# A change to a kernel

A Trainium2 kernel in raw Bass. Each change is traced through the code before it is run; then its result is given, and at the end why.

## The inputs

From the reference program:

~~~python
D_MODEL = 2048
BATCH = 1
SEQ = 256
DEPTH = 1
S5_WIDTH = D_MODEL // 2
S5_GROUP = 16
S5_GROUPS = S5_WIDTH // S5_GROUP
S5_STATE = 64
S5_DT_MIN = 0.001
S5_DT_MAX = 0.1
DN_HEADS = 8
DN_DK = 128
DN_DV = 128
DN_QK_WIDTH = DN_HEADS * DN_DK
DN_V_WIDTH = DN_HEADS * DN_DV
DN_CONV = 4
DN_CHUNK = 64
DN_DT_MIN = 0.001
DN_DT_MAX = 0.1
FFN_DIM = 5632
FFN_CONV = 3
NORM_EPS = 1e-6
OFF_U = S5_WIDTH
OFF_QKV = OFF_U + 2 * DN_QK_WIDTH + DN_V_WIDTH
OFF_Z = OFF_QKV + DN_V_WIDTH
OFF_BETA = OFF_Z + DN_HEADS
OFF_ALPHA = OFF_BETA + DN_HEADS
OFF_GS = OFF_ALPHA + D_MODEL
N_IN = OFF_GS + D_MODEL
SPLITS = [OFF_U, OFF_QKV, OFF_Z, OFF_BETA, OFF_ALPHA, OFF_GS]
GRID_W = 64
CTX_LEN = 256
D_MIX = D_MODEL
D_ATTN = D_MIX // 2
D_RWKV = D_MIX - D_ATTN
HEAD_DIM = 64
N_HEADS_A = D_ATTN // HEAD_DIM
N_KV_HEADS = 4
GQA_GROUP = N_HEADS_A // N_KV_HEADS
WINDOW = 128
BLOCK = 128
BAND = BLOCK + 2 * WINDOW
ROPE_BASE = 10000.0
RWKV_HEAD = 64
N_HEADS_R = D_RWKV // RWKV_HEAD
def setup_inputs(seed=0):
    out = dict(first_inputs(seed))
    for name, value in second_inputs(seed + 1).items():
        if name != "x":
            out[name + "_2"] = value
    return out
def setup_inputs(seed=0):
    import zlib
    import numpy as np
    out = dict(_drawn_inputs(seed))
    spreads = {}
    factors = {'mix_norm_w': 4.271,
     's5_log_dt': 38.352,
     's5_a_re': 64.0,
     's5_a_im': 38.128,
     's5_b_re': 52.584,
     's5_b_im': 54.912,
     's5_c_re': 53.32,
     's5_c_im': 53.736,
     'dn_norm_w': 8.0,
     'ffn_norm_w': 3.855,
     'final_norm_w': 2.742,
     'ada_b_2': 2.781,
     'norm1_g_2': 5.249,
     'norm2_g_2': 26.113,
     'attn_sink_2': 8.0,
     'w_up_2': 13.557,
     'k_k_2': 200.0,
     'k_a_2': 5.173,
     'lnx_g_2': 172.43,
     'lnx_b_2': 200.0,
     'w0_2': 3.664}
    for name, (base, spread) in spreads.items():
        noise = np.random.default_rng([zlib.crc32(name.encode()), seed]).standard_normal(out[name].shape)
        drawn = base * np.exp(spread * noise) if base else spread * noise
        out[name] = jnp.asarray(drawn.astype(out[name].dtype))
    for name, factor in factors.items():
        out[name] = (out[name] * factor).astype(out[name].dtype)
    return out
~~~

## The kernel

This version passes the check below. Parts that the changes do not touch are left out, as marked.

~~~python
import concourse.bass as bass
from concourse import mybir
from contextlib import ExitStack
import numpy as np
F32 = mybir.dt.float32
F32R = mybir.dt.float32r
U32 = mybir.dt.uint32
ALU = mybir.AluOpType
ACT = mybir.ActivationFunctionType
AX = mybir.AxisListType
ds = bass.ds
P = 128
T = 256
# ... lines 14 to 33 left out
    def did(self, name):
        assert self.names[self.k % len(self.names)] == name, (self.names[self.k % len(self.names)], name)
        self.k += 1
        return self.sem
    def at(self, i, name):
        return self.sem, i * len(self.names) + (self.names.index(name) + 1)
    def before(self, i, bodies=1):
# ... lines 41 to 44 left out
for _n, _c in PHASES:
# ... lines 46 to 50 left out
TURN0, _t = {}, 0
for _n, _c in PHASES:
# ... lines 53 to 61 left out
for _n, _c in PARAMS:
# ... lines 63 to 65 left out
def program(nc, d):
    ctx = ExitStack()
    with ctx:
        base = (nc.sbuf_base + 63) // 64 * 64
        def sb(name, shape, offset, dt=F32):
            return nc.alloc_sbuf_tensor_at(name, [P] + list(shape), dt, offset=base + int(offset * KB))
        def sem(name):
            return ctx.enter_context(nc.semaphore(name))
        def steps(name, names):
            return Steps(sem(name), names.split())
# ... lines 76 to 80 left out
        ident = sb("ident", [P], 83.5)
# ... lines 82 to 96 left out
        def pcol(name, n=0, width=1):
            return par[:, COL[name] + n:COL[name] + n + width]
# ... lines 99 to 104 left out
        ada_row, ada_row_d, ada_row_t = sb("ada_row", [512], TMP + 6), sb("ada_row_d", [512], H0 + 17.25), sb("ada_row_t", [512], 60)
# ... lines 106 to 159 left out
        po = [ctx.enter_context(nc.psum_tensor(f"po{n}", [P, 512], F32)) for n in range(4)]
        pa = [ctx.enter_context(nc.psum_tensor(f"pa{n}", [P, 512], F32)) for n in range(4)]
# ... lines 162 to 191 left out
        def split_hi(act, rnd, k, width=PW, ring=4):
# ... lines 193 to 197 left out
            act.activation(w_hi[:, k % 4, 0:width], raw[:, k // 2 % ring, (k % 2) * PW:(k % 2) * PW + width],
                           ACT.Copy).then_inc(hi_ready, 1)
# ... lines 200 to 205 left out
        def products(pe, rnd, k, tiles, bank, act_hi, act_lo, first, last, turn=None, split=None):
            if turn is not None:
                pe.wait_ge(free[bank], turn)
# ... lines 209 to 276 left out
        def split_quarter_act(act, q, out_hi, n, shift=None, h=hf):
            act.wait_ge(*nb_v.at(n, HQ[q]))
            if shift is None:
                last = act.activation(out_hi[:, 4 * q:4 * q + 4, :], h[:, 4 * q:4 * q + 4, :], ACT.Copy)
            else:
                for t in range(4 * q, 4 * q + 4):
                    last = act.activation(out_hi[:, t, :], h[:, t, :], ACT.Identity, bias=shift(t))
            last.then_inc(sa.did(f"hi{q}"), 1)
        def split_quarter_dve(dve, m, q, out_lo, out_hi, shift=None, h=hf):
            s = slice(4 * q, 4 * q + 4)
# ... lines 287 to 300 left out
        def split_act(act, m, out_hi, n, shift=None):
            for q in range(4):
                act.wait_ge(*nv.at(n, ("h0", "h1", "h2", "h")[q]))
                if shift is None:
                    act.activation(out_hi[:, 4 * q:4 * q + 4, :], hf[:, 4 * q:4 * q + 4, :], ACT.Copy)\
                       .then_inc(sa.did(f"hi{q}"), 1)
                else:
                    for t in range(4 * q, 4 * q + 4):
                        last = act.activation(out_hi[:, t, :], hf[:, t, :], ACT.Identity, bias=shift(t))
# ... lines 310 to 316 left out
            eng.sem_inc(settled, 1)
        def quarters(bank):
# ... lines 319 to 325 stand in the diff
        ATT_FIRST = 4 * (ADA_S5 + ADA_DN)
        def ada_slot(m):
# ... lines 328 to 331 left out
        ada_used, ada_copied, ada_cols, ada_read = sem("ada_used"), sem("ada_copied"), sem("ada_cols"), sem("ada_read")
# ... lines 333 to 338 left out
        s5cv = steps("s5_coef_dve", "p1 p2 done")
# ... lines 340 to 347 left out
        unv = steps("unit_dve", q_names(["zero one hot s0 s1 eps rec"] + [f"mul{p}" for p in range(8)]))
# ... lines 349 to 352 left out
        dnv = steps("dn_v", q_names(["df kb el qg kg kd em at aqm aq init"]
                                    + [f"ur{c} st{c}" for c in range(NCH)] + ["var"]))
        dnp = steps("dn_p", q_names(["eg be gc kt kk kq vt"] + [f"ks{c} vn{c} o{c} st{c}" for c in range(NCH)] + ["sum"]))
# ... lines 356 to 377 left out
        def ada_chunk(pe, m, bank):
            c = m % 4
            w, landed, times = ada_slot(m)
            pe.wait_ge(landed, times * 16)
            for t in range(4):
                mm = pe.matmul(bank[32 * t:32 * t + 2, :], cve[:, 4 * c + t, :], w[:, t * 512:t * 512 + 512],
                               start=c == 0, stop=c == 3)
            mm.then_inc(ada_used, 1)
        def ada_columns(pe, b, row, out):
            pe.wait_ge(ada_copied, b + 1)
            for s in range(4):
                mm = pe.matmul(out[:, 2 * s:2 * s + 2], row[:, s * P:s * P + P], ada_sel[:], start=True, stop=True)
            mm.then_inc(ada_cols, 1)
        def ada_act(act, b, row, bank):
            act.wait_ge(ada_used, b * 4 + 4)
            if b:
                act.wait_ge(ada_cols, b)
            act.activation(row[:], bank[:], ACT.Copy).then_inc(ada_copied, 1)
        def ada_dve(dve, b, out):
            dve.wait_ge(ada_cols, b + 1)
            m = out[:, 0:8].rearrange("p (n s) -> p n s", s=2)
            last = dve.tensor_tensor(mod[:, 4 * b:4 * b + 4], m[:, :, 0], pcol("ada_b", 4 * b, 4), ALU.add)
            if b < 8:
                last = dve.tensor_tensor(modc[:, 4 * b:4 * b + 4], m[:, :, 1], pcol("ada_b", 4 * b, 4), ALU.add)
            last.then_inc(ada_read, 1)
        def ada_sel_dve(dve, link):
            link(dve.tensor_tensor(ada_sel[:], ident[:, 0:2], ident[:, 32:34], ALU.add))
            link(dve.tensor_tensor(ada_sel[:], ada_sel[:], ident[:, 64:66], ALU.add))
            dve.tensor_tensor(ada_sel[:], ada_sel[:], ident[:, 96:98], ALU.add).then_inc(ada_sel_set, 1)
# ... lines 407 to 436 left out
        def s5_coef_act(act):
            act.activation(s_w[:, 0, :], pcol("log_dt", 0, 32), ACT.Exp).then_inc(s5ca.did("dt"), 1)
            for _ in range(3):
                yield
            act.wait_ge(*s5cv.at(0, "p1"))
            act.activation(s_w[:, 2, :], s_w[:, 1, :], ACT.Exp).then_inc(s5ca.did("mag"), 1)
            act.wait_ge(*s5cv.at(0, "p2"))
            act.activation(s_w[:, 6, :], s_w[:, 3, :], ACT.Sin).then_inc(s5ca.did("sin"), 1)
            act.activation(s_w[:, 7, :], s_w[:, 3, :], ACT.Sin, scale=0.5).then_inc(s5ca.did("half"), 1)
            yield
        def s5_coef_dve(dve, link):
# ... lines 448 to 451 left out
            dve.tensor_tensor(w(1), lr, w(0), ALU.mult).then_inc(s5cv.did("p1"), 1)
# ... lines 453 to 457 left out
            dve.tensor_scalar(w(3), w(3), PI_IN, -PI_IN, ALU.min, ALU.max).then_inc(s5cv.did("p2"), 1)
# ... lines 459 to 484 left out
        for _b in range(ADA_S5):
# ... lines 486 to 501 left out
        def gate_out(act, n):
            act.wait_ge(used, (ROUND0["w_in"] + 10) * 8 + 2 * n + 2)
            act.activation(gates[:, n, :], gate_bank(n), ACT.Copy).then_inc(free[n % 4], 1)
# ... lines 505 to 508 left out
        def s5_act(act):
            def turns(n):
# ... lines 511 to 513 left out
                act.activation(s_fr[:, n % 2, :], s_io[:], ACT.Copy, scale=th, bias=MAGIC).then_inc(s5r.did("f0"), 1)
                act.wait_ge(*s5r.at(n, "f0"))
                act.activation(s_fr[:, n % 2, :], s_fr[:, n % 2, :], ACT.Copy, bias=-MAGIC).then_inc(s5r.did("f1"), 1)
# ... lines 517 to 525 left out
            def trig(n):
# ... lines 527 to 530 left out
                act.activation(s_sin[:, b, 0, :], s_fr[:, b, :], ACT.Sin, scale=2 * PI_IN).then_inc(s5g.did("sp"), 1)
                act.activation(s_sin[:, b, 1, :], s_fr[:, b, :], ACT.Sin, scale=-2 * PI_IN).then_inc(s5g.did("sn"), 1)
                if n:
                    act.wait_ge(*s5g.at(n - 1, "cos"))
                act.activation(s_hs[:], s_fr[:, b, :], ACT.Sin, scale=PI_IN).then_inc(s5g.did("hs"), 1)
                act.wait_ge(*s5g.at(n, "hs"))
                act.activation(s_hs[:], s_hs[:], ACT.Square).then_inc(s5g.did("sq"), 1)
            def cosine(n):
# ... lines 539 to 541 left out
                act.activation(s_cos[:, n % 2, :], s_hs[:], ACT.Copy, scale=-2.0, bias=1.0).then_inc(s5g.did("cos"), 1)
# ... lines 543 to 642 left out
        def s5_pe(pe):
# ... lines 644 to 661 left out
            def columns(b):
                if b >= 2:
                    pe.wait_ge(ada_read, b - 1)
                ada_columns(pe, b, ada_row, ada_out(b))
            gate = pieces(pe, "w_in", 8, 10, h_hi, h_lo, 16, gate_bank, three_banks("w_in", 10))
            for n in range(S5_N):
# ... lines 668 to 674 left out
                for m in ADA_AT[n]:
                    if m % 4 == 0 and m:
                        pe.wait_ge(ada_copied, m // 4)
# ... lines 678 to 726 left out
        def unit_dve(dve):
# ... lines 728 to 731 left out
            dve.tensor_copy(n_hot[S], ident[S, 0:16].unsqueeze(2).broadcast_to([16, 16, P])).then_inc(unv.did("hot"), 1)
            yield
            dve.tensor_reduce(n_s[S], ident[S, 0:8], AX.X, ALU.add).then_inc(unv.did("s0"), 1)
            dve.wait_ge(*unv.at(0, "s0"))
            dve.tensor_scalar(n_s[S], n_s[S], float(P) - 1.0, 1.0, ALU.mult, ALU.add).then_inc(unv.did("s1"), 1)
# ... lines 737 to 741 left out
            dve.wait_ge(*unv.at(0, "s1"))
# ... lines 743 to 757 left out
        def rows_act(act):
# ... lines 759 to 763 left out
            act.activation(d_g[H8, 1, :], d_g[H8, 1, :], ACT.Exp).then_inc(rwa.did("exp"), 1)
            act.wait_ge(*rwa.at(0, "exp"))
            act.activation(d_g[H8, 1, :], d_g[H8, 1, :], ACT.Ln, bias=1.0).then_inc(rwa.did("ln"), 1)
            act.activation(d_ea[H8], pcol("a_log")[H8], ACT.Exp).then_inc(rwa.did("ea"), 1)
# ... lines 768 to 770 left out
            act.activation(d_rows[H8, 1, :], d_rows[H8, 0, :], ACT.Exp).then_inc(rwa.did("egc"), 1)
            act.wait_ge(*rwv.at(0, "kdec"))
            act.activation(d_g[H8, 0, :], d_g[H8, 0, :], ACT.Exp).then_inc(rwa.did("kdec"), 1)
# ... lines 774 to 780 left out
        def rows_dve(dve, link):
            g0, g1 = d_g[H8, 0, :], d_g[H8, 1, :]
# ... lines 783 to 790 left out
            dve.tensor_tensor(g1, g1, g0, ALU.min).then_inc(rwv.did("neg"), 1)
# ... lines 792 to 795 left out
            dve.tensor_scalar(g1, g1, d_ea[H8], -1.0, ALU.mult, ALU.mult).then_inc(rwv.did("g"), 1)
# ... lines 797 to 846 left out
        def invert_dve(dve, n, sets, masks):
            for by_pe, by_dve, (i_a, i_t, i_tt, i_p), b, want in sets:
                dve.tensor_tensor(i_tt, i_a, over(masks[:, 0:1, :], i_p), ALU.mult).then_inc(by_dve, 1)
            for by_pe, by_dve, (i_a, i_t, i_tt, i_p), b, want in sets:
                dve.wait_ge(by_dve, n * 17 + 1)
                dve.tensor_tensor(i_tt, i_tt, over(ident[:].unsqueeze(1), i_p), ALU.add).then_inc(by_dve, 1)
# ... lines 853 to 881 left out
        def narrow(bank, first=0):
# ... lines 883 to 943 left out
        def tok(c):
            return c // 2, slice(C * (c % 2), C * (c % 2) + C)
        DN_TURNS = 27
        DN_SPAN = 4 * DN_TURNS
# ... lines 948 to 958 stand in the diff
            yield
            act.wait_ge(*dnv.at(i, "df"))
            act.activation(d_e1[:], d_e1[:], ACT.Exp).then_inc(dna.did("e1"), 1)
# ... lines 962 to 965 left out
            for a in range(2):
                for t in range(2):
                    m = a * 2 + t
                    last = act.activation(d_bv[:, m, :], pa[3][:, m * P:m * P + P], ACT.Copy,
                                          scale=d_cols[:, t, 1, 2 * i + a:2 * i + a + 1])
# ... lines 971 to 977 left out
            for c in range(NCH):
# ... lines 979 to 981 left out
                act.activation(d_vn[r], pa[1][r, 0:2 * P].rearrange("p (a n) -> p a n", a=2), ACT.Copy)\
# ... lines 983 to 986 left out
            act.wait_ge(*dnp.at(i, f"st{NCH - 1}"))
            b2 = pa[2][:].rearrange("p (a t) -> p a t", a=2)
            act.activation(d_qg[:], b2, ACT.Square).then_inc(dna.did("sq"), 1)
            act.activation(d_o[:], b2, ACT.Copy).then_inc(dna.did("o"), 1)
# ... lines 991 to 1008 left out
        def dn_dve(dve, i):
# ... lines 1010 to 1022 left out
            dve.tensor_tensor(d_kb[:], b2(2), k, ALU.mult).then_inc(dnv.did("kb"), 1)
# ... lines 1024 to 1026 left out
            dve.wait_ge(*dnv.at(i, "kb"))
# ... lines 1028 to 1040 left out
            dve.tensor_tensor(i_a[:], b4(0), i_a[:], ALU.mult).then_inc(dnv.did("at"), 1)
# ... lines 1042 to 1048 left out
            for c in range(NCH):
# ... lines 1050 to 1058 left out
                dve.wait_ge(*dnp.at(i, f"st{c}"))
# ... lines 1060 to 1062 left out
                last.then_inc(dnv.did(f"st{c}"), 1)
# ... lines 1064 to 1067 left out
        def dn_pe(pe, i):
# ... lines 1069 to 1086 left out
            pe.wait_ge(*dnv.at(i, "kb"))
# ... lines 1088 to 1098 left out
            for c in range(NCH):
                t, r = tok(c)
                cols = slice(c * C, c * C + C)
                if c:
                    pe.wait_ge(*dnv.at(i, f"st{c - 1}"))
# ... lines 1104 to 1113 left out
                for a in range(2):
                    o = slice(a * T + c * C, a * T + c * C + C)
# ... lines 1116 to 1120 left out
                mm.then_inc(dnp.did(f"st{c}"), 1)
# ... lines 1122 to 1127 left out
        def dn_glu_act(act):
            for i in range(4):
                dn = dn_act(act, i)
                for t in range(DN_TURNS):
# ... lines 1132 to 1134 left out
                    if t >= 6 and t % 6 == 0:
                        k = t // 3 - 1
                        act.wait_ge(used, glu_round(i) * 8 + k + 1)
# ... lines 1138 to 1146 stand in the diff
                for t in range(DN_TURNS):
                    next(dn)
                    if t < 24 and t % 3 == 2:
                        split_lo(dve, glu_round(i), t // 3 + LOOK, ring=2)
                    if t >= 7 and t % 6 == 1:
# ... lines 1152 to 1154 left out
                        dve.tensor_tensor(gsg[:, 1, :], glu_bank(i * 8 + k - 1), gsg[:, 0, :], ALU.mult)\
                           .then_inc(free[(k - 1) % 4], 1)
                        dve.wait_ge(*freed("glu", i, 8, k - 1))
# ... lines 1158 to 1166 stand in the diff
            glu = pieces(pe, "glu", 4, 0, ys_hi, ys_lo, 8, glu_bank, three_banks("glu", 0))
            for i in range(4):
                dn = dn_pe(pe, i)
                for t in range(DN_TURNS):
                    next(dn)
                    late = 0 if i else 2
                    if i == 0 and t == late:
# ... lines 1174 to 1186 stand in the diff
        T2 = 2 * T
        zkv = sb("zkv", [16, T2], A0 + 32)
        zk, zv = zkv[:, 0:8, :], zkv[:, 8:16, :]
# ... lines 1190 to 1195 left out
        AT = A0 + 78.25
        t_cos = sb("t_cos", [T], AT)
        t_sin = sb("t_sin", [T], AT + 1)
# ... lines 1199 to 1205 stand in the diff
        t_pt = sb("t_pt", [4, 4, P], A0 + 16)
        def pair(name, shape, offset, size):
            return [sb(f"{name}{e}", shape, offset + e * size) for e in range(2)]
# ... lines 1209 to 1214 left out
        j_a = {x: pair(f"j_a_{x}", [4, C], A0 + 16 + 2 * n, 1) for n, x in enumerate("cl")}
        j_inv = {x: pair(f"j_inv_{x}", [4, C], A0 + 20 + 2 * n, 1) for n, x in enumerate("cl")}
# ... lines 1217 to 1228 left out
        k_rst, k_rows, k_gt = (sb(n, [T], R4 + o) for o, n in enumerate(("k_rst", "k_rows", "k_gt")))
# ... lines 1230 to 1241 left out
        xc_in = sem("xc_in")
        att_in, rwk_in = sem("att_in"), sem("rwk_in")
        k_up_in, k_gate_in = sem("k_up_in"), sem("k_gate_in")
# ... lines 1245 to 1253 stand in the diff
            out = []
            for s in range(NCH):
                for n in per_chunk(s, x == "l" and s == NCH - 1, x == "c" and s == 0):
# ... lines 1257 to 1260 left out
        pre_p = {x: steps(f"pre_p_{x}", "s0 s1 a0 a1 vt bk0 bk1 hd0 hd1 im0 im1 nt0 nt1 nv0 nv1 "
                          + lat(x, "bh ab0 ab1 kh ak0 ak1 ") + "sum " + lat(x, "bonus")) for x in "cl"}
        pre_a = {x: steps(f"pre_a_{x}", "vs s0 s1 a0 t0 a1 t1 pk vt gi0 g0 gi1 g1 bk0 bk1 nv0 nv1") for x in "cl"}
# ... lines 1264 to 1281 left out
        X, I, inv_bank = (pa[2], po[2]), (pa[0], po[0], pa[1], po[1]), (pa[3], po[3])
# ... lines 1283 to 1285 left out
        def mix_scales(dve, link, row, scale, g):
            link(dve.scalar_tensor_tensor(nscale[:, row, :], scale, 1.0, pcol(g, 0, KD), ALU.add, ALU.mult))
# ... lines 1288 to 1366 left out
        def under_q_act(act):
            for s in range(32):
                if s + 1 in NORM_AT:
# ... lines 1370 to 1375 left out
                    act.activation(n_sqs[:, j % 2, :], zk[:, j, :], ACT.Square, scale=pcol("k_k", j))\
# ... lines 1377 to 1380 left out
                if s - 1 in VT_AT:
                    j = VT_AT[s - 1]
                    act.wait_ge(vtp, j + 1)
                    act.activation(t_v[:, :, j * P:j * P + P], pa[1][:].rearrange("p (n c) -> p n c", n=4), ACT.Copy)\
                       .then_inc(vta, 1)
                yield
        def under_q_dve(dve):
            for s in range(32):
# ... lines 1389 to 1401 left out
                if s - 1 in ROPE_AT:
# ... lines 1403 to 1407 left out
                    dve.wait_ge(*rov.at(n, "cos"))
                    dve.tensor_tensor(tile, tile, t_rot[:], ALU.add).then_inc(rov.did("add"), 1)
# ... lines 1410 to 1459 stand in the diff
                act.activation(t_pt[:, n], quarters(po[n % 2]), ACT.Copy).then_inc(ata.did(f"t{n}"), 1)
            turned(0)
            turned(1)
# ... lines 1463 to 1488 stand in the diff
            st = t_st[b % 2]
            dve.wait_ge(*aea.at(b, "e"))
            dve.tensor_tensor(st[:, 2, :], st[:, 2, :], st[:, 3, :], ALU.add).then_inc(agv.did("den"), 1)
# ... lines 1492 to 1502 stand in the diff
                if k % 4 == 1 and f == 0:
                    act.wait_ge(*freed(phase, i, 4, k // 2))
                    act.activation(conv_a[:], conv_a[:], ACT.Silu).then_inc(ff_silu, 1)
                if k % 4 == 1 and f == 1:
                    act.wait_ge(used, rnd * 8 + k + 1)
                    act.wait_ge(ff_prod, j + KF)
                    act.activation(conv_a[:], po[k // 2][:, 0:T], ACT.Silu).then_inc(free[k // 2], 1)
                if k % 4 == 3:
                    act.wait_ge(ff_prod, j + (KF * f + 1))
                    settle(act)
                    act.activation(f_hi[:, ds(j, 1), :], conv_v[:], ACT.Copy).then_inc(ff_hi, 1)
            round_act(act, phase, 22, body)
        def ffn_up_dve(dve, phase, f, round_dve, conv):
            def body(i, rnd, k):
# ... lines 1517 to 1522 left out
                if k % 4 == 3:
# ... lines 1524 to 1530 left out
                    else:
                        dve.wait_ge(*freed(phase, i, 4, o - 1))
                        dve.tensor_tensor(conv_v[:], po[o][:, 0:T], conv_a[:], ALU.mult).then_inc(free[o], 1)
# ... lines 1534 to 1613 left out
        def two(bank, first=0):
# ... lines 1615 to 1617 left out
        def prep_pe(pe, j, x, q):
            A, V, Q = pre_a[x], pre_v[x], pre_p[x]
# ... lines 1620 to 1718 left out
        def prep_act(act, j, x, q):
            A, V, Q = pre_a[x], pre_v[x], pre_p[x]
# ... lines 1721 to 1724 left out
            for n, (out, col) in enumerate(((k_s, "w0"), (k_a, "a0"))):
                for e in range(2):
                    act.wait_ge(*Q.at(j, f"a{e}"))
                    settle(act)
                    act.activation(out[e][:], I[e][:, n * T:n * T + T], ACT.Sigmoid,
                                   bias=par[:, ds(j + (COL[col] + 8 * e), 1)]).then_inc(A.did(f"{'sa'[n]}{e}"), 1)
                    if n:
                        act.wait_ge(*A.at(j, f"a{e}"))
                        settle(act)
                        act.activation(k_kd[e][:], k_a[e][:], ACT.Identity, bias=k_oka[:, ds(j, 1)],
                                       scale=par[:, ds(j + COL["k_a"], 1)]).then_inc(A.did(f"t{e}"), 1)
# ... lines 1736 to 1738 left out
            act.activation(k_vt[:, B], two(I[2]), ACT.Copy).then_inc(A.did("vt"), 1)
            for e in range(2):
                act.wait_ge(*V.at(j, f"cs{e}"))
                act.activation(k_gi[e][:], k_cs[e][:], ACT.Exp, scale=DECAY).then_inc(A.did(f"gi{e}"), 1)
                act.activation(k_g[e][:, U], k_cs[e][:], ACT.Exp, scale=-DECAY).then_inc(A.did(f"g{e}"), 1)
# ... lines 1744 to 1751 left out
            for e in range(2):
                act.wait_ge(*Q.at(j, f"nv{e}"))
                act.activation(k_nv[e][:, U], two(I[2 + e]), ACT.Copy).then_inc(A.did(f"nv{e}"), 1)
            yield
            yield
        def prep_pool(pool, j, x, q):
            A, G = pre_a[x], pre_g[x]
# ... lines 1759 to 1779 left out
        def prep_dve(dve, j, x, q):
            A, V, Q = pre_a[x], pre_v[x], pre_p[x]
# ... lines 1782 to 1784 left out
            def scale(name, e=0):
# ... lines 1786 to 1819 left out
            dve.wait_ge(*A.at(j, "g1"))
# ... lines 1821 to 1866 left out
        def chunk_pe(pe, j, x, q):
            A, V, Q = ch_a[x], ch_v[x], ch_p[x]
# ... lines 1869 to 1921 left out
        def chunk_act(act, j, x, q):
            for s in range(NCH):
# ... lines 1924 to 1934 left out
                for e in range(2):
                    r = half(order(e)[s] % 2)
                    act.wait_ge(*ch_p[x].at(j, f"u{e}_{s}"))
                    act.activation(k_u[e][r], X[e][r, P:2 * P], ACT.Copy).then_inc(ch_a[x].did(f"u{e}_{s}"), 1)
                yield
                yield
        def chunk_dve(dve, j, x, q):
            V, Q = ch_v[x], ch_p[x]
            U = slot(x, q)
            for s in range(NCH):
# ... lines 1945 to 1955 left out
                for e in range(2):
# ... lines 1957 to 1962 left out
                    if zero:
                        dve.tensor_scalar(k_S[e][:], X[e][:, 0:P], g, None, ALU.mult).then_inc(V.did(f"sa{e}_{s}"), 1)
# ... lines 1965 to 1983 left out
        def post_act(act, j, q):
            act.wait_ge(*ch_p["l"].at(j, f"d0_{NCH - 1}"))
            act.activation(k_y[:], X[0][:, T:T2], ACT.Copy).then_inc(po_a.did("y0"), 1)
            yield
            act.wait_ge(*po_p.at(j, "gate"))
            act.activation(k_gt[:], I[2][:, 0:T], ACT.Copy).then_inc(po_a.did("gt"), 1)
# ... lines 1990 to 1997 left out
        def post_dve(dve, j, q):
# ... lines 1999 to 2001 left out
            def scale(name):
# ... lines 2003 to 2005 left out
            dve.tensor_tensor(k_y[:], X[1][:, T:T2], k_y[:], ALU.add).then_inc(po_v.did("y1"), 1)
# ... lines 2007 to 2027 left out
        def first_keys_dve(dve):
            dve.wait_ge(rows_rec, 1)
            dve.tensor_copy(k_rows[0:32], n_rows[0:32]).then_inc(home, 1)
            dve.tensor_scalar(k_oka[:], pcol("k_a", 0, 8), -1.0, 1.0, ALU.mult, ALU.add).then_inc(home, 1)
            dve.wait_ge(ada_read, 24)
            for e in range(2):
                dve.memset(X[e][:, 0:P], 0.0).then_inc(home, 1)
# ... lines 2035 to 2046 left out
        def load_ada_att(sp):
# ... lines 2048 to 2051 left out
            sp.wait_ge(*ata.before(8))
            sp.wait_ge(*atp.before(8))
# ... lines 2054 to 2091 left out
        def down_and_norms_dve(dve, link):
# ... lines 2093 to 2098 left out
            for i in range(4):
                for q in range(24):
                    rnd = i * 3 + (ROUND0["ffn_down"] + q // 8)
                    if q % 6 == 5:
# ... lines 2103 to 2105 left out
                        dve.tensor_tensor(x[:, n, :], po[o][:, 0:T], x[:, n, :], ALU.add).then_inc(free[o], 1)
# ... lines 2107 to 2143 left out
            for t in range(KD):
                ins = dve.scalar_tensor_tensor(x[:, t, :], x[:, t, :], pcol("final_norm", t), rstd_c, ALU.mult, ALU.mult)
# ... lines 2146 to 2155 left out
        def block2_pool(pool):
# ... lines 2157 to 2159 left out
            for t, n in ((t_cos, "t_cos"), (t_sin, "t_sin"), (t_perm, "t_perm"), (t_band, "t_band")):
                pool.dma_start(t[:], d[n]).then_inc(att_in, 16)
            pool.wait_ge(*ata.before(8))
            pool.wait_ge(*atp.before(8))
# ... lines 2164 to 2166 left out
        def block2_act(act, round_act):
            def on_kv(i, rnd, k):
                if k % 2:
                    act.wait_ge(used, rnd * 8 + k + 1)
                    settle(act)
                    act.activation(kv[:, ds(k // 2, 1), :], po[k // 2][:], ACT.Copy).then_inc(free[k // 2], 1)
# ... lines 2173 to 2177 left out
            for r in range(6, 10):
                for k in range(8):
                    rnd = r + ROUND0["w_in2"]
                    split_hi(act, rnd, k + LOOK)
                    if r < 8 and k % 2:
                        act.wait_ge(used, rnd * 8 + k + 1)
                        act.activation(q[:, (r - 6) * 4 + k // 2, :], po[k // 2][:, 0:T], ACT.Copy).then_inc(free[k // 2], 1)
                    next(under)
# ... lines 2186 to 2191 stand in the diff
            norm_pick(act, 0).then_inc(home, 1)
            act.wait_ge(home, 5)
            rk_act(act)
            act.wait_ge(*po_v.before(8))
            for n, src in enumerate((q, zr)):
                for m in range(2):
                    s = slice(8 * n + 4 * m, 8 * n + 4 * m + 4)
                    act.activation(o_hi[:, s, :], src[:, 4 * m:4 * m + 4, :], ACT.Copy).then_inc(sa.did(f"hi{2 * n + m}"), 1)
# ... lines 2200 to 2206 left out
        def block2_dve(dve, round_dve, conv):
# ... lines 2208 to 2212 left out
            link(dve.tensor_tensor(ts0[:], pcol("ts_prev", 0, 28), pcol("ts_next", 0, 28), ALU.add))
            link(dve.tensor_scalar(ts0[:], ts0[:], -1.0, 1.0, ALU.mult, ALU.add))
            def shift_round(dst, n0, base_n, at0, wide=True):
                def body(i, rnd, k):
                    if k % 2:
# ... lines 2218 to 2221 left out
                        shifted(dve, out, po[o][:, 0:w], ds(i * 4 + (base_n + o), 1), wide,
                                i * 8 + (at0 + 2 * o), free[o])
                return body
            def low_round(i, rnd, k):
                if k % 2:
# ... lines 2227 to 2230 left out
                    shifted(dve, out, po[o][:, 0:T2 if o < 2 else T], slice(n, n + 1), o < 2, i * 8 + (32 + 2 * o), free[o])
# ... lines 2232 to 2237 left out
            for r in range(6, 10):
                for k in range(8):
                    rnd = r + ROUND0["w_in2"]
                    if r >= 8 and k % 2:
                        o, n = k // 2, (r - 8) * 4 + k // 2
                        dve.wait_ge(used, rnd * 8 + k + 1)
                        shifted(dve, zr[:, n, :], po[o][:, 0:T], slice(18 + n, 19 + n), False, 40 + 2 * n, free[o])
                    next(under)
# ... lines 2246 to 2260 stand in the diff
            for n, src in enumerate((q, zr)):
                for m in range(2):
                    s = slice(8 * n + 4 * m, 8 * n + 4 * m + 4)
# ... lines 2264 to 2266 left out
            def on_out(i, rnd, k):
                if k % 2:
# ... lines 2269 to 2271 left out
                    dve.scalar_tensor_tensor(xt, po[o][:, 0:T], mod[:, ds(i * 4 + (32 + o), 1)], xt,
# ... lines 2273 to 2285 left out
            for n in range(4):
                scaled_dve(dve, n, lambda t: pcol("final2", t), x, rstd[:])
        def block2_pe(pe):
# ... lines 2289 to 2291 left out
            pe.wait_ge(*rov.before(10))
            pe.wait_ge(vta, 2)
            att_scores_pe(pe, 0)
# ... lines 2295 to 2304 stand in the diff
            pe.wait_ge(*k0v.at(0, "zero"))
            pe.matmul(pa[1][:, 0:T], k_pick[0:32], k_rows[0:32], start=True, stop=True).then_inc(k0p.did("norm"), 1)
            pe.wait_ge(*k0v.at(0, "kk"))
# ... lines 2308 to 2319 left out
        def load_phase(sp, phase, name, rounds, first=False, between=None, after=None):
            if first:
                load_round(sp, chunk_rows(name), 0, 0, first=True)
            elif between is not None:
# ... lines 2324 to 2326 left out
            elif after is not None:
                load_round(sp, chunk_rows(name), ROUND0[phase], 0, chunks=(0, 1), ring=after)
                sp.wait_ge(ada_used, 4 * (ADA_S5 + ADA_DN))
# ... lines 2330 to 2332 left out
        def load_gates_and_ada(sp):
            w_in = chunk_rows("w_in")
            for n in range(S5_N + 2):
# ... lines 2336 to 2340 left out
                    sp.wait_ge(lo_ready, (ROUND0["w_in"] + 10) * 8)
                if n >= 2:
                    for m in ADA_AT[n - 2]:
# ... lines 2344 to 2350 stand in the diff
                if what == "glu":
                    load_round(sp, chunk_rows("glu"), ROUND0["glu"] + n // 4, n // 4 * 4, chunks=(n % 4,), ring=2)
                else:
# ... lines 2354 to 2365 left out
        def _(sp):
# ... lines 2367 to 2371 left out
            sp.dma_start(ident[:], d["ident"]).then_inc(par_in, 16)
# ... lines 2373 to 2389 left out
        def _(act):
# ... lines 2391 to 2411 left out
            for r in range(2):
                for k in range(8):
                    split_hi(act, r, k + LOOK)
                    if k % 2:
                        act.wait_ge(used, r * 8 + k + 1)
                        act.activation(u[:, r * 4 + k // 2, :], evacuate(k // 2), ACT.Copy).then_inc(free[k // 2], 1)
# ... lines 2418 to 2438 left out
            for h in range(2):
                act.activation(ys_hi[:, 4 * h:4 * h + 4, :], u[:, 4 * h:4 * h + 4, :], ACT.Copy).then_inc(branch_done, 1)
# ... lines 2441 to 2443 left out
            act.activation(yd_hi[:], z[:], ACT.Copy).then_inc(branch_done, 1)
            def on_merge(i, rnd, k):
# ... lines 2446 to 2448 left out
                act.activation(m_hi[:, o, :], gates[:, o, :], ACT.Copy).then_inc(mrg_a, 1)
# ... lines 2450 to 2458 left out
        def _(dve):
# ... lines 2460 to 2532 left out
            dve.tensor_copy(d_hot[H8], ident[H8, 0:8].unsqueeze(2).broadcast_to([HEADS, 8, P])).then_inc(dn_wide, 1)
            dve.wait_ge(mask_in, 16)
            dve.wait_ge(gate_done, 8)
            dve.memset(po[3][:], 0.0).then_inc(ada_zero, 1)
# ... lines 2537 to 2553 left out
            def on_out(i, rnd, k):
                if k % 2:
# ... lines 2556 to 2558 left out
                    dve.tensor_tensor(xt, po[o][:, 0:T], xt, ALU.add).then_inc(free[o], 1)
# ... lines 2560 to 2568 left out
        def _(pe):
# ... lines 2570 to 2595 left out
            pe.wait_ge(ada_read, ADA_S5)
# ... lines 2597 to 2600 left out
            pe.wait_ge(ada_read, ADA_S5 + ADA_DN)
# ... lines 2602 to 2636 left out
    before = same & (t[:, None] < t[None, :])
# ... lines 2638 to 2769 left out
~~~

## The check

Each version is built for the chip and then run in the instruction-level simulator with its race detector on. The run must end, and the outputs must be finite and agree with the reference within bounds. A version can fail by a data race, a semaphore race, a deadlock, NaN or inf, wrong values, a read of memory that it has not written, or a refusal by the build. The simulator fills memory that was never written with NaN and refuses most reads of bytes that still belong to an earlier tile.

## Change 1, to the kernel above

~~~diff
--- before.py
+++ after.py
@@ -319,7 +319,7 @@
             return bank[:].rearrange("p (m s) -> p m s", m=4)
         def b4(n):
             return quarters(pa[n])
-        ADA_S5, ADA_DN, ADA_ATT = 10, 6, 8
+        ADA_S5, ADA_DN, ADA_ATT = 10, 10, 4
         ada_landed = [sem("ada_landed0"), sem("ada_landed1")]
         att_landed = [sem(f"ada_att_landed{n}") for n in range(3)]
         ada_third = sb("ada_third", [2 * PW], A0 + 24)
@@ -948,11 +948,12 @@
         DN_ADA = {}
         for _b in range(ADA_DN):
             _t = _b * DN_SPAN // ADA_DN
-            for _c in range(4):
-                DN_ADA[_t + 3 * _c] = ("chunk", 4 * (ADA_S5 + _b) + _c)
-            DN_ADA[_t + 10] = ("row", ADA_S5 + _b)
-            DN_ADA[_t + 12] = ("columns", ADA_S5 + _b)
-            DN_ADA[_t + 14] = ("read", ADA_S5 + _b)
+            for _c, _at in enumerate((0, 2, 5, 7)):
+                DN_ADA.setdefault(_t + _at, []).append(("chunk", 4 * (ADA_S5 + _b) + _c))
+            for _what, _at in (("row", 8), ("columns", 10), ("read", 12)):
+                DN_ADA.setdefault(min(_t + _at, DN_SPAN - 1), []).append((_what, ADA_S5 + _b))
+        def dn_ada_out(b):
+            return po[0][:, T + b % 2 * 8:T + b % 2 * 8 + 8]
         def dn_in(i):
             return (qkv[:, 2 * i + o:2 * i + o + 2, :] for o in (0, 8, 16))
         def dn_act(act, i):
@@ -1138,9 +1139,9 @@
                         if i or k > 1:
                             act.wait_ge(*glu_v.before(i * 4 + k // 2))
                         act.activation(gsg[:, 0, :], glu_bank(i * 8 + k), ACT.Sigmoid).then_inc(free[k % 4], 1)
-                    what, b = DN_ADA.get(i * DN_TURNS + t, (None, 0))
-                    if what == "row":
-                        ada_act(act, b, ada_row_d, po[3])
+                    for what, b in DN_ADA.get(i * DN_TURNS + t, ()):
+                        if what == "row":
+                            ada_act(act, b, ada_row_d, po[3])
         def dn_glu_dve(dve):
             for i in range(4):
                 dn = dn_dve(dve, i)
@@ -1158,9 +1159,9 @@
                         dve.tensor_tensor(gates[:, n, :], gates[:, n, :], gsg[:, 1, :], ALU.mult)\
                            .then_inc(glu_v.did("out"), 1)
                         dve.wait_ge(*glu_v.at(n, "out"))
-                    what, b = DN_ADA.get(i * DN_TURNS + t, (None, 0))
-                    if what == "read":
-                        ada_dve(dve, b, po[3])
+                    for what, b in DN_ADA.get(i * DN_TURNS + t, ()):
+                        if what == "read":
+                            ada_dve(dve, b, dn_ada_out(b))
             for _ in dn_tail_dve(dve, 3):
                 pass
         def dn_glu_pe(pe):
@@ -1174,13 +1175,15 @@
                         pe.wait_ge(branch_lo, 2)
                     if late <= t < 24 + late:
                         next(glu)
-                    what, b = DN_ADA.get(i * DN_TURNS + t, (None, 0))
-                    if what == "chunk":
-                        if b % 4 == 0:
-                            pe.wait_ge(ada_read, b // 4)
-                        ada_chunk(pe, b, po[3])
-                    if what == "columns":
-                        ada_columns(pe, b, ada_row_d, po[3])
+                    for what, b in DN_ADA.get(i * DN_TURNS + t, ()):
+                        if what == "columns":
+                            if b >= ADA_S5 + 2:
+                                pe.wait_ge(ada_read, b - 1)
+                            ada_columns(pe, b, ada_row_d, dn_ada_out(b))
+                        if what == "chunk":
+                            if b % 4 == 0 and b > 4 * ADA_S5:
+                                pe.wait_ge(ada_copied, b // 4)
+                            ada_chunk(pe, b, po[3])
         xc = sb("xc", [KD, T], H0)
         acc_c = sb("acc_c", [2 * T], H0 + 16)
         rstd_c = par[:, COL["ffn_conv"]:COL["ffn_conv"] + T]
@@ -1199,7 +1202,7 @@
         t_perm = sb("t_perm", [P], AT + 2)
         t_rot = sb("t_rot", [T], AT + 2.5)
         t_band = sb("t_band", [2, T2], AT + 3.5)
-        t_dg = sb("t_dg", [4, P], AT + 7.5)
+        t_o = [sb(f"t_o{e}", [T], AT + 7.5 + e) for e in range(2)]
         t_st = [sb(f"t_st{e}", [4, 4], AT + 9.5 + e / 16) for e in range(2)]
         t_v = sb("t_v", [4, T], H0 + 16)
         t_s = [sb(f"t_s{e}", [4, T2], A0 + 8 * e) for e in range(2)]
@@ -1245,9 +1248,10 @@
         rop = steps("rope_pe", "rot")
         rov = steps("rope_dve", "sin cos add")
         vtp, vta = sem("att_v_pe"), sem("att_v_act")
-        asp, asv = steps("att_s_pe", "s0 s1 s2 s3"), steps("att_s_dve", "s0 s1 s2 s3 m0 m1 m2 m3 c n d")
-        aea, agv = steps("att_e_act", "p0 p1 p2 p3 e"), steps("att_g_dve", "den r g0 g1 g2 g3")
-        atp, ata = steps("att_t_pe", "t0 t1 t2 t3 o"), steps("att_t_act", "t0 t1 t2 t3 o")
+        asp, asv = steps("att_s_pe", "s0 s2 s1 s3"), steps("att_s_dve", "s0 s2 s1 s3 n d")
+        aea, agv = steps("att_e_act", "p0 p1 p2 p3 e"), steps("att_g_dve", "den r o")
+        atp, ata = steps("att_t_pe", "t0 t1 t2 t3 o"), steps("att_t_act", "t0 t1 t2 t3")
+        otp, ota = steps("att_o_pe", "o"), steps("att_o_act", "q")
         low_a = sem("low_act")
         PERIOD = ("O C V C P O V C V O P C O V C O V P C V C O P V O C P O V C P V C P V C P V C P").split()
         def by_chunk(first, per_chunk, x):
@@ -1410,50 +1414,68 @@
                     dve.wait_ge(*rov.at(n, "add"))
                 yield
         ADA0 = ADA_S5 + ADA_DN
+        def att_rows(n):
+            return slice(64 * (n // 2), 64 * (n // 2) + 64), n % 2 * P
         def att_scores_pe(pe, b):
-            for n in range(4):
-                r, q0 = slice(64 * (n // 2), 64 * (n // 2) + 64), n % 2 * P
+            for n in (0, 2, 1, 3):
+                r, q0 = att_rows(n)
                 if b:
                     pe.wait_ge(*asv.at(b - 1, f"s{n}"))
                 pe.matmul(pa[n][:], q[r, b, q0:q0 + P], kv[r, b // 4, :], start=True, stop=True)\
                   .then_inc(asp.did(f"s{n}"), 1)
         def att_columns_pe(pe, b):
-            pe.wait_ge(*ata.at(b, "o"))
-            ada_columns(pe, ADA0 + b, ada_row_t, po[2])
+            ada_columns(pe, b, ada_row_t, po[3])
+        def att_chunk_pe(pe, b, c):
+            ada_chunk(pe, (ADA0 + b // 2) * 4 + b % 2 * 2 + c, po[3])
+        def att_turn_pe(pe, b):
+            pe.wait_ge(*agv.at(b, "o"))
+            if b:
+                pe.wait_ge(*ota.at(b - 1, "q"))
+            for h in range(2):
+                mm = pe.transpose(po[2][:, T + h * P:T + h * P + P], t_o[b % 2][:, h * P:h * P + P], ident[:])
+            mm.then_inc(otp.did("o"), 1)
         def att_pe(pe, b):
+            if b % 2 == 0 and b:
+                att_columns_pe(pe, ADA0 + b // 2 - 1)
             for n in range(4):
-                if b and n == 0:
-                    pe.wait_ge(ada_copied, ADA0 + b)
-                ada_chunk(pe, (ADA0 + b) * 4 + n, po[3])
-                pe.wait_ge(*agv.at(b, f"g{n}"))
+                pe.wait_ge(*aea.at(b, f"p{n}"))
                 if n >= 2:
                     pe.wait_ge(*ata.at(b, f"t{n - 2}"))
                 elif b:
                     pe.wait_ge(*ata.at(b - 1, f"t{n + 2}"))
                 for kb in range(4):
-                    mm = pe.matmul(po[n % 2][:, kb * P:kb * P + P], t_s[b % 2][:, n, kb * P:kb * P + P], t_dg[:, n, :],
-                                   start=True, stop=True)
+                    mm = pe.transpose(po[n % 2][:, kb * P:kb * P + P], t_s[b % 2][:, n, kb * P:kb * P + P], ident[:])
                 mm.then_inc(atp.did(f"t{n}"), 1)
-            if b:
-                pe.wait_ge(ada_read, ADA0 + b)
+                if n == 1 and b:
+                    att_turn_pe(pe, b - 1)
+                if n == 3:
+                    if b % 2 == 0 and b:
+                        pe.wait_ge(ada_read, ADA0 + b // 2)
+                    att_chunk_pe(pe, b, 0)
             for n in range(4):
-                r, q0 = slice(64 * (n // 2), 64 * (n // 2) + 64), n % 2 * P
+                a, h = n // 2, n % 2
                 pe.wait_ge(*ata.at(b, f"t{n}"))
-                vcol = slice((2 * (b // 4) + n // 2) * 64, (2 * (b // 4) + n // 2) * 64 + 64)
+                if n == 0 and b:
+                    pe.wait_ge(*agv.at(b - 1, "o"))
+                vcol = slice((2 * (b // 4) + a) * 64, (2 * (b // 4) + a) * 64 + 64)
                 for kb in range(4):
-                    mm = pe.matmul(po[2][r, q0:q0 + P], t_v[:, kb, vcol], t_pt[:, n, kb, :],
+                    mm = pe.matmul(po[2][:, (2 * h + a) * 64:(2 * h + a) * 64 + 64], t_pt[:, n, kb, :], t_v[:, kb, vcol],
                                    start=kb == 0, stop=kb == 3)
             mm.then_inc(atp.did("o"), 1)
+            att_chunk_pe(pe, b, 1)
         def att_exp_act(act, b, heads):
             st = t_st[b % 2]
             for n in heads:
                 if n == 0:
                     act.wait_ge(*asv.at(b, "n"))
-                act.activation(t_s[b % 2][:, n, :], t_s[b % 2][:, n, :], ACT.Exp, bias=st[:, 1, n:n + 1], scale=0.125,
+                act.activation(t_s[b % 2][:, n, :], t_s[b % 2][:, n, :], ACT.Exp, bias=st[:, 1, n:n + 1],
                                accum_out=st[:, 2, n:n + 1]).then_inc(aea.did(f"p{n}"), 1)
                 if n == 3:
                     act.wait_ge(*asv.at(b, "d"))
                     act.activation(st[:, 3, :], st[:, 3, :], ACT.Exp).then_inc(aea.did("e"), 1)
+        def att_query_act(act, b):
+            act.wait_ge(*otp.at(b, "o"))
+            act.activation(q[:, b, :], po[2][:, T:2 * T], ACT.Copy).then_inc(ota.did("q"), 1)
         def att_act(act, b):
             def turned(n):
                 act.wait_ge(*atp.at(b, f"t{n}"))
@@ -1463,26 +1485,24 @@
             if b < 7:
                 att_exp_act(act, b + 1, (0, 1))
             turned(2)
+            turned(3)
+            if b:
+                att_query_act(act, b - 1)
             if b < 7:
                 att_exp_act(act, b + 1, (2, 3))
-            turned(3)
-            ada_act(act, ADA0 + b, ada_row_t, po[3])
-            act.wait_ge(*atp.at(b, "o"))
-            act.activation(q[:, b, :], po[2][:, 0:T], ACT.Copy).then_inc(ata.did("o"), 1)
+            if b % 2:
+                ada_act(act, ADA0 + b // 2, ada_row_t, po[3])
         def att_scores_dve(dve, b):
             sink = pcol("sink", 2 * b, 2).unsqueeze(2).broadcast_to([P, 2, 2])
             st = [t_st[b % 2][:, k, :].rearrange("p (a n) -> p a n", a=2) for k in range(4)]
             if b > 1:
                 dve.wait_ge(*atp.at(b - 2, "t3"))
-            for n in range(4):
+            for n in (0, 2, 1, 3):
                 dve.wait_ge(*asp.at(b, f"s{n}"))
-                dve.tensor_tensor(t_s[b % 2][:, n, :], pa[n][:], t_band[:, n % 2, :], ALU.add).then_inc(asv.did(f"s{n}"), 1)
-            for n in range(4):
-                dve.wait_ge(*asv.at(b, f"s{n}"))
-                dve.tensor_reduce(t_st[b % 2][:, 0, n:n + 1], t_s[b % 2][:, n, :], AX.X, ALU.max).then_inc(asv.did(f"m{n}"), 1)
-            dve.wait_ge(*asv.at(b, "m3"))
-            dve.scalar_tensor_tensor(st[0], st[0], 0.125, sink, ALU.mult, ALU.max).then_inc(asv.did("c"), 1)
-            dve.wait_ge(*asv.at(b, "c"))
+                dve.tensor_tensor_reduce(t_s[b % 2][:, n, :], pa[n][:], t_band[:, n % 2, :], 0.125,
+                                         pcol("sink", 2 * b + n // 2), ALU.add, ALU.max,
+                                         t_st[b % 2][:, 0, n:n + 1]).then_inc(asv.did(f"s{n}"), 1)
+            dve.wait_ge(*asv.at(b, "s3"))
             dve.tensor_scalar(st[1], st[0], -1.0, None, ALU.mult).then_inc(asv.did("n"), 1)
             dve.tensor_tensor(st[3], sink, st[0], ALU.subtract).then_inc(asv.did("d"), 1)
         def att_scale_dve(dve, b):
@@ -1492,11 +1512,12 @@
             dve.wait_ge(*agv.at(b, "den"))
             dve.reciprocal(st[:, 2, :], st[:, 2, :]).then_inc(agv.did("r"), 1)
             dve.wait_ge(*agv.at(b, "r"))
-            for n in range(4):
-                if b:
-                    dve.wait_ge(*atp.at(b - 1, f"t{n}"))
-                dve.tensor_scalar(t_dg[:, n, :], ident[:], st[:, 2, n:n + 1], None, ALU.mult)\
-                   .then_inc(agv.did(f"g{n}"), 1)
+            dve.wait_ge(*atp.at(b, "o"))
+            if b >= 2:
+                dve.wait_ge(*otp.at(b - 2, "o"))
+            share = st[:, 2, :].rearrange("p (a h) -> p h a", a=2).unsqueeze(3).broadcast_to([P, 2, 2, 64])
+            four = lambda v: v.rearrange("p (h a c) -> p h a c", h=2, a=2)
+            dve.tensor_tensor(four(t_o[b % 2][:]), four(po[2][:, 0:T]), share, ALU.mult).then_inc(agv.did("o"), 1)
         def ffn_up_act(act, phase, f, round_act):
             def body(i, rnd, k):
                 j = i * 2 + k // 4
@@ -2186,6 +2207,7 @@
             att_exp_act(act, 0, range(4))
             for b in range(8):
                 att_act(act, b)
+            att_query_act(act, 7)
             act.activation(zl[:, 0, :], zl[:, 0, :], ACT.Tanh).then_inc(low_a, 1)
             act.activation(zg[:, 0, :], zg[:, 0, :], ACT.Sigmoid).then_inc(low_a, 1)
             act.activation(zg[:, 1, :], zg[:, 1, :], ACT.Sigmoid).then_inc(low_a, 1)
@@ -2246,15 +2268,13 @@
                     split_lo(dve, rnd, k + LOOK)
             all_freed(dve, "w_out2")
             att_scores_dve(dve, 0)
-            att_scale_dve(dve, 0)
             for b in range(8):
                 if b < 7:
                     att_scores_dve(dve, b + 1)
-                if b:
-                    ada_dve(dve, ADA0 + b - 1, po[2])
-                if b < 7:
-                    att_scale_dve(dve, b + 1)
-            ada_dve(dve, ADA0 + 7, po[2])
+                if b % 2 == 0 and b:
+                    ada_dve(dve, ADA0 + b // 2 - 1, po[3])
+                att_scale_dve(dve, b)
+            ada_dve(dve, ADA0 + 3, po[3])
             dve.wait_ge(rwk_in, 48)
             first_keys_dve(dve)
             rk_dve(dve)
@@ -2295,10 +2315,9 @@
             for b in range(8):
                 if b < 7:
                     att_scores_pe(pe, b + 1)
-                if b:
-                    att_columns_pe(pe, b - 1)
                 att_pe(pe, b)
-            att_columns_pe(pe, 7)
+            att_turn_pe(pe, 7)
+            att_columns_pe(pe, ADA0 + 3)
             pe.wait_ge(low_a, 3)
             pe.wait_ge(ada_read, 24)
             pe.wait_ge(rwk_in, 48)
@@ -2344,7 +2363,7 @@
                         ada_load(sp, m)
         def load_glu_and_ada(sp):
             first = 4 * ADA_S5
-            at = {b: t for t, (what, b) in DN_ADA.items() if what == "chunk"}
+            at = {b: t for t, actions in DN_ADA.items() for what, b in actions if what == "chunk"}
             turn = {("glu", n): DN_TURNS * (n // 4) + 6 * (n % 4) - (19 if n % 4 < 2 else 16) for n in range(16)}
             turn.update({("ada", m): at[m - 2] + 0.5 if m >= first + 2 else -12.5 for m in at})
             for what, n in sorted(turn, key=turn.get):
~~~

### Trace

1. Hunks in order.
 - `ADA_S5, ADA_DN, ADA_ATT = 10, 10, 4`: 24 blocks as before; four move from attention to the DN phase.
 - `DN_ADA`: dict of lists; new turns; columns go to `po[0][:, T + b % 2 * 8 ...]`.
 - `dn_glu_act`, `dn_glu_dve`, `dn_glu_pe`: loop over the lists; PE waits change.
 - `t_dg` (2 KiB at AT+7.5) becomes two 1 KiB `t_o`.
 - Step lists: `asv` reordered, `agv` "den r o", `ata` loses "o", `otp`/`ota` new.
 - `att_*_pe`: transposes of unscaled probabilities into po[0]/po[1], output in `po[2][:, 0:T]`, its transpose in `po[2][:, T:2T]`, two ada chunks per b in po[3].
 - `att_*_act`, `att_*_dve`: fused `tensor_tensor_reduce`, late division, `att_query_act`.
 - Drivers: tail calls; loader comprehension follows the lists.

2. Schedule arithmetic. `_t` is 0, 10, 21, 32, 43, 54, 64, 75, 86, 97. For `_b`=0: chunks at 0, 2, 5, 7, row 8, columns 10, read 12. `_b`=1 starts at 10, so turn 10 holds columns(10) and then chunk 44, in that list order. Chunk 44 waits `ada_copied` 11, set by the row at 8. For `_b`=9: chunks to 104, row 105, columns 107, read clipped from 109 to 107. DVE's read waits `ada_cols`. No cycle among printed waits. Chunk 40 loses its `ada_read` wait, but `pe.wait_ge(ada_read, ADA_S5)` still stands at 2597.

3. Does dn_ada_out share a bank safely? Columns use `start=True`, and the Trainium skill's PSUM page says such a matmul clears written bits over the whole 2 KiB bank on the quadrants written. `glu` pieces are issued turn by turn, 24 per round for 8 outputs, so three per output; an output group may be open between turns. If glu outputs rotate as n % 3 over po[0..2], then after turn 20 (pieces 2..20, 19 issued) output 6 would be open in po[0], and columns at turn 20 would clear its bits. `glu_bank`, `three_banks` and `pieces` are left out, so this remains a possibility of wrong values. The read of columns two blocks back is ordered, by `pe.wait_ge(ada_read, b - 1)`; no wait printed there names a glu evacuation of po[0].

4. Score path. PE order 0, 2, 1, 3 matches `asp` and `asv` lists, so each `did` assertion holds. Head n uses sink `2 * b + n // 2`, equal to the earlier broadcast over (a, n). Scale 0.125 moves from the exponent into the reduce, and Exp drops `scale=0.125`. One tensor input is PSUM, the other is SBUF `t_band`. `asv` "s3" is last of the four, so the wait before `st[1]` covers all four maxima. Whether the builder takes this form of `tensor_tensor_reduce` is not shown by any line.

5. Layout. Output is [query, (2h+a)*64 + c], with `t_pt` stationary and `t_v` moving. `share` gives h step 1, a step 2, c step 0: three free dims, matching `four`. Transposing column block h gives partitions (a, c), columns h*P + query, the same layout as the old `po[2][r, q0:q0 + P]`. Values agree.

6. Ada in attention. b=0: chunks 80, 81; b=1: 82, 83; row(20) on ACT at b=1; columns(20) at the head of b=2; chunk 84 waits `ada_read` 21. DVE at b=2 runs `ada_dve(20)` after scores(3), whose PE matmuls were issued before att_pe(2). No deadlock, and no columns fall inside an open chunk group. At b=7: chunks 94, 95, row(23), then `att_columns_pe(23)`. `ada_read` reaches 24.

7. po[2] during attention, trip b=3. PE: t0, t1, then `att_turn_pe(2)` writes `po[2][:, 512 B.. columns T:2T]` after `agv` o(2) and `ota` q(1); then t2, t3; then output groups write `po[2][:, 0:T]`. ("512 B" is wrong: the columns 256..511 are byte 1024 on.) The output groups wait for `ata.at(b, t{n})` and `agv.at(b - 1, "o")`. ACT runs turned(3), then `att_query_act(2)` reading `po[2][:, T:2*T]`.

8. What orders that query read against the output matmuls? PE's n=3 group waits for ata t3, which ACT raises just before the query read. `ota.at(b - 1, "q")` is waited only in the next turn, `att_turn_pe(3)` in trip b=4. So the n=3 matmuls and the query read start from the same event, on one bank and the same quadrants, with disjoint columns. The PSUM page says this pairing collides whichever columns are touched. Likewise DVE's `t_o` product reads `po[2][:, 0:T]` after atp o(3), not ordered with ACT's query read. The old code had none of this: `ata` "o" was waited before po[2] was written again.

9. The end-of-attention handoff. `load_ada_att` and `block2_pool` still wait `ata.before(8)` and `atp.before(8)`. `ata` now ends at t3(7), and atp's last step is o(7). After that come: chunk 95 reading its weight slot, DVE reading `t_st[1]` and writing `t_o[1]`, PE transposing `t_o[1]`, and columns(23) reading `ada_row_t`. Formerly g3 and the chunks preceded atp t3/o, and ata o covered the output. Now loads released by those two waits are not ordered behind these accesses. The destinations (2054 on, 2164-2166) are left out; a load over any of these buffers would be a plain data race. A shrunken counter guarding unchanged reuse is a real weakness.

10. Other reuse checks. `t_o[b % 2]` rewrite waits otp(b-2). `t_s[b % 2]` rewrite waits atp(b-2, t3). `t_pt` slot n of b is written by ACT after transposes; the previous reader o(b-1) precedes those on PE in order, and MATMULs complete in program order. `t_st` rewrite for b+1 follows scale(b-1) on DVE, whose waits on `aea` e and `agv` den cover the rows that DVE rewrites. `first_keys_dve` memsets `po[2][:, 0:P]` after `ada_read` 24, but no wait covers `att_query_act(7)`, again the same bank. PE's later writes wait `low_a` 3, which ACT raises behind that query.

11. Weighing. Deadlock and layout close. The printed fault is unordered sharing of po[2] by PE, ACT and DVE, met from b=1 on, seconded by the unshifted end waits of step 9; both are data races. The written-bit loss of step 3 is possible and depends on unseen bank choice. A checker that compares bytes alone, with loads that land elsewhere and without the written-bit loss of step 3, would leave the version passing. The forecast is a data race, with moderate confidence.

Verdict before the run: it fails with a data race (chance of passing: 36 in 100).

### Result

The version failed with a data race.

~~~text
PsumBankConflict: PSUM bank conflict (core 0): DVE READ(po0) and the earlier PE WRITE(po0) both use PSUM bank 0, partitions 0-31, and nothing orders them: the earlier instruction is PE instruction #4042 and engine DVE is only synchronized with PE instructions through #4033.
Prior Instruction I-15355 :  PE Matmult out=[dt.float32@po0_set:[[512, 128], [1, 256]]] in=[dt.float32r@ys_hi_121_set+1280:[[2048, 128], [1, 256]], dt.float32r@w_hi_51_set+3712:[[4096, 128], [1, 128]]] start_tensor_calc=False stop_tensor_calc=False tile_size=(128, 128) tile_position=(0, 0) 
Current Instruction I-6980 : DVE TensorTensor wait:S[ada_cols]>=11 out=[dt.float32@mod_60_set+40:[[96, 128], [1, 4]]] in=[dt.float32@po0_set+256:[[512, 128], [2, 4]], dt.float32@par_53_set+555:[[803, 128], [1, 4]]] op=AluOpType.add  update:S[ada_read]++1
~~~

## Trying a fix

DVE I-6980 is `ada_dve` for block 10, reading `po[0]` from column 256 after `ada_cols` 11. PE I-15355 is a `glu` product writing columns 0 to 255 of that bank. `dn_ada_out` put the columns and their read there; `ada_cols` covers the columns matmuls, not the `glu` products PE issues later. Step 3 named the shared bank but not this pair.

`po[3]` serves only ada here, so columns return there, with the next block's first chunk behind `ada_read`; a wait on `po[0]` would still leave open `glu` groups exposed. Chunks at 0, 0, 2, 2 and read at 7 precede the next start at 10.

Steps 8 and 9 name the same slip on `po[2]` and in the attention handoffs: in this try `ota` is to gate the output matmuls, the memset and the loads.

~~~diff
--- before.py
+++ after.py
@@ -949,10 +949,8 @@
         for _b in range(ADA_DN):
             _t = _b * DN_SPAN // ADA_DN
-            for _c, _at in enumerate((0, 2, 5, 7)):
+            for _c, _at in enumerate((0, 0, 2, 2)):
                 DN_ADA.setdefault(_t + _at, []).append(("chunk", 4 * (ADA_S5 + _b) + _c))
-            for _what, _at in (("row", 8), ("columns", 10), ("read", 12)):
+            for _what, _at in (("row", 3), ("columns", 5), ("read", 7)):
                 DN_ADA.setdefault(min(_t + _at, DN_SPAN - 1), []).append((_what, ADA_S5 + _b))
-        def dn_ada_out(b):
-            return po[0][:, T + b % 2 * 8:T + b % 2 * 8 + 8]
         def dn_in(i):
             return (qkv[:, 2 * i + o:2 * i + o + 2, :] for o in (0, 8, 16))
@@ -1162,5 +1160,5 @@
                     for what, b in DN_ADA.get(i * DN_TURNS + t, ()):
                         if what == "read":
-                            ada_dve(dve, b, dn_ada_out(b))
+                            ada_dve(dve, b, po[3])
             for _ in dn_tail_dve(dve, 3):
                 pass
@@ -1178,10 +1176,8 @@
                     for what, b in DN_ADA.get(i * DN_TURNS + t, ()):
                         if what == "columns":
-                            if b >= ADA_S5 + 2:
-                                pe.wait_ge(ada_read, b - 1)
-                            ada_columns(pe, b, ada_row_d, dn_ada_out(b))
+                            ada_columns(pe, b, ada_row_d, po[3])
                         if what == "chunk":
-                            if b % 4 == 0 and b > 4 * ADA_S5:
-                                pe.wait_ge(ada_copied, b // 4)
+                            if b % 4 == 0:
+                                pe.wait_ge(ada_read, b // 4)
                             ada_chunk(pe, b, po[3])
         xc = sb("xc", [KD, T], H0)
@@ -1457,5 +1453,5 @@
                 pe.wait_ge(*ata.at(b, f"t{n}"))
                 if n == 0 and b:
-                    pe.wait_ge(*agv.at(b - 1, "o"))
+                    pe.wait_ge(*ota.at(b - 1, "q"))
                 vcol = slice((2 * (b // 4) + a) * 64, (2 * (b // 4) + a) * 64 + 64)
                 for kb in range(4):
@@ -2071,5 +2067,5 @@
             for m in range(4 * (ADA_S5 + ADA_DN), 96):
                 ada_load(sp, m)
-            sp.wait_ge(*ata.before(8))
+            sp.wait_ge(*ota.at(7, "q"))
             sp.wait_ge(*atp.before(8))
             rk_loads(sp)
@@ -2181,5 +2177,5 @@
             for t, n in ((t_cos, "t_cos"), (t_sin, "t_sin"), (t_perm, "t_perm"), (t_band, "t_band")):
                 pool.dma_start(t[:], d[n]).then_inc(att_in, 16)
-            pool.wait_ge(*ata.before(8))
+            pool.wait_ge(*ota.at(7, "q"))
             pool.wait_ge(*atp.before(8))
             for t, n in ((k_masks, "k_masks"), (k_bd, "k_bd"), (k_rst, "k_rst")):
@@ -2276,4 +2272,5 @@
                 att_scale_dve(dve, b)
             ada_dve(dve, ADA0 + 3, po[3])
+            dve.wait_ge(*ota.at(7, "q"))
             dve.wait_ge(rwk_in, 48)
             first_keys_dve(dve)
~~~

In `po[3]` the chunks, row copy, columns and read form one chain through `ada_used`, `ada_copied`, `ada_cols` and `ada_read`, apart from `glu`. The query copy now precedes the next output matmuls and the final reuse. The new risk is a deadlock: PE at turn 10 waits for a DVE read at turn 7, and the `dn` turns are left out. A hidden fault in the attention loads or the fused reduce also remains possible; passing seems more likely than not. Chance of passing: 66 in 100.

The patched version passed the check.

The pass confirms that the timetable does not deadlock in the simulator; the patched version was not run on a chip. The patch cures the fault and gives up the overlap of a block's columns with the next block's chunks. No run tested the `ota` hunks alone. "`po[3]` serves only ada here" and the gating of the loads by `ota` rest on left-out lines. The memset that the try groups under steps 8 and 9 is named in step 10. The `ota` wait in `att_turn_pe` is now redundant.

## Why change 1 failed

The deciding rule comes from the message and from the Trainium skill's PSUM page: a TensorE write and a VectorE read of one bank and quadrant at the same time collide even at disjoint columns. Before the change, columns and read shared `po[3]`, and `pe.wait_ge(ada_read, b // 4)` held back the next chunk. If the two overlap in time, a chip raises `PSUM_COLLISION` and the read may be wrong (not run).

The trace in hindsight. The trace forecast the right outcome by a wrong first cause: step 8's po[2] pair, not po[0]. Step 3 held the right bank, but pursued cleared bits and a glu evacuation, never the DVE read against later glu matmuls. Its n % 3 rotation was a guess; the message confirms only that glu writes po0. Cleared bits remain unsettled, though the patched version no longer writes columns there.

Step 2 misnumbers a line: by the markers around it, `pe.wait_ge(ada_read, ADA_S5)` is line 2596, not 2597.

Step 9 counts the read of `ada_row_t` by columns(23) among what is exposed now. The passing version also issued its last columns after `ata` "o" of b=7, so the old waits did not cover that read, and `ota` does not cover it either.

Step 11's "both are data races" overreaches for step 9, whose load destinations are left out.

Step 8's po[2] fault stands in the code of the failing version, though no run reported it. The patched version orders that pair with a wait on `ota`.

To carry over. When a PSUM result moves to unused columns of another bank, list every access by another engine to the same bank and quadrants that nothing orders against the consumer's read, whichever columns it touches. That includes the producer's own later writes, which a wait on its increment does not hold back.
